# A change to a kernel

A Trainium2 kernel in Tile. Each change is traced through the code before it is run; then its result is given, and at the end why.

## The inputs

From the reference program:

~~~python
D_MODEL = 1024
BATCH = 1
SEQ = 512
DEPTH = 2
HEAD_DIM = 64
GRID_W = 64
Q_BLOCK = 128
EPS = 1e-6
NEG_BIG = -1e30
F_MIN = 1e-6
A_HEADS = 6
A_KV_HEADS = 2
ROPE_THETA = 10000.0
B_HEADS = 4
B_KEY_DIM = 64
B_CHUNK = 64
C_HEADS = 6
C_KV_HEADS = 2
C_BRANCHES = ((128, 1), (512, 4), (2048, 16))
D_FF = 2816
CONV_W = 3
A_W = A_HEADS * HEAD_DIM
B_W = B_HEADS * HEAD_DIM
B_K = B_HEADS * B_KEY_DIM
C_W = C_HEADS * HEAD_DIM
MIX_W = A_W + B_W + C_W
SPLITS = (A_W, A_KV_HEADS * HEAD_DIM, A_KV_HEADS * HEAD_DIM,
          B_K, B_K, B_K, B_W, B_W,
          C_W, C_KV_HEADS * HEAD_DIM, C_KV_HEADS * HEAD_DIM)
IN_W = sum(SPLITS)
DEPTH_2 = 1
CTX_LEN = 256
A_CHUNK = 2 * GRID_W
A_WIDTH = D_MODEL
A_GROUPS = 8
A_GROUP_DIM = A_WIDTH // A_GROUPS
GLA_HEADS = 4
GLA_DK = D_MODEL // 2
GLA_DV = D_MODEL
GLA_HEAD_K = GLA_DK // GLA_HEADS
GLA_HEAD_V = GLA_DV // GLA_HEADS
GLA_GATE_RANK = 16
GLA_TAU = 16.0
GLA_CHUNK = 64
N_EXPERTS = 16
N_EXPERT_GROUPS = 4
TOP_K = 2
def setup_inputs(seed=0):
    out = dict(first_inputs(seed))
    for name, value in second_inputs(seed + 1).items():
        if name != "x":
            out[name + "_2"] = value
    return out
def setup_inputs(seed=0):
    import zlib
    import numpy as np
    out = dict(_drawn_inputs(seed))
    spreads = {}
    factors = {'norm_g': 3.765,
     'a_q_norm': 8.0,
     'a_k_norm': 8.0,
     'b_out_norm': 5.973,
     'c_q_norm': 8.0,
     'c_k_norm': 8.0,
     'conv_b': 3.76,
     'ctx_2': 6.189,
     'c_ctx_2': 8.0,
     'b_mod_2': 3.534,
     'g_norm1_2': 8.0,
     'g_norm2_2': 38.08,
     'b_gate2_2': 6.697,
     'gla_norm_g_2': 184.089,
     'sgu_ln_g_2': 64.0,
     'sgu_ln_b_2': 143.262,
     'sgu_b_2': 64.0,
     'b_branch_2': 29.939,
     'b_router_2': 49.217,
     'g_final_2': 179.898}
    for name, (base, spread) in spreads.items():
        noise = np.random.default_rng([zlib.crc32(name.encode()), seed]).standard_normal(out[name].shape)
        drawn = base * np.exp(spread * noise) if base else spread * noise
        out[name] = __import__('jax').numpy.asarray(drawn.astype(out[name].dtype))
    for name, factor in factors.items():
        out[name] = (out[name] * factor).astype(out[name].dtype)
    return out
~~~

## The kernel

This version passes the check below. Parts that the changes do not touch are left out, as marked.

~~~python
import math
from contextlib import ExitStack, contextmanager, nullcontext
from itertools import chain
import numpy as np
import concourse.bass as bass
import concourse.tile as tile
from concourse import mybir
F32 = mybir.dt.float32
F32R = mybir.dt.float32r
I32 = mybir.dt.int32
BF16 = mybir.dt.bfloat16
AF = mybir.ActivationFunctionType
ALU = mybir.AluOpType
AX = mybir.AxisListType
PSUM = bass.MemoryType.PSUM
DRAM = bass.MemoryType.DRAM
P = 128
D = 1024
S = 512
KD = D // P
NT = S // P
# ... lines 22 to 27 left out
NCT = CTX // P
E = 16
DE = 1536
IN2 = 7200
EXTRA = 7
BLOCKS = E + EXTRA + 1
# ... lines 34 to 36 left out
def host_constants():
    out = {}
    out["c_ident"] = np.eye(P, dtype=np.float32)
    n_rows = S // 64
    row = np.repeat(np.arange(n_rows), 64).astype(np.float32)
    col = np.tile(np.arange(64), n_rows).astype(np.float32)
    inv = (np.float32(10000.0) ** (-np.arange(0, 32, 2, dtype=np.float32) / np.float32(32.0))).astype(np.float32)
    ar = (row[:, None] * inv).astype(np.float32)
    ac = (col[:, None] * inv).astype(np.float32)
    cos = np.concatenate([np.cos(ar), np.cos(ar), np.cos(ac), np.cos(ac)], axis=1)
    sin = np.concatenate([-np.sin(ar), np.sin(ar), -np.sin(ac), np.sin(ac)], axis=1)
    rope = np.stack([cos, sin], axis=1).astype(np.float32)
    out["c_rope"] = np.ascontiguousarray(rope.reshape(NT, P, 2, 64).transpose(1, 0, 2, 3))
    d = np.arange(P)[:, None] - (np.arange(896) - 384)[None, :]
    ad = np.abs(d)
    mult = ((ad <= 64).astype(np.float64) + ((ad <= 256) & (ad % 4 == 0)) + ((ad <= 1024) & (ad % 16 == 0)))
    slopes = (2.0 ** (-8.0 * np.arange(1, 7) / 6)).astype(np.float32)
    tab = np.where(mult[None] > 0, np.log(np.maximum(mult[None], 1.0)) - slopes[:, None, None].astype(np.float64) * ad[None],
                   NEG_BIG).astype(np.float32)
    out["c_bias"] = np.ascontiguousarray(tab)
    s = np.arange(P)[:, None]
    t = np.arange(P)[None, :]
    masks = []
    for h in LEVELS[1:]:
        masks.append((s // (2 * h) == t // (2 * h)) & (s // h != t // h))
    same8 = s // 8 == t // 8
    masks.append(same8 & (s <= t))
    masks.append(same8 & (s >= t))
    same64 = s // 64 == t // 64
    masks.append(same64 & (s <= t))
    masks.append(same64 & (s >= t))
    masks.append(s < t)
    out["c_mask"] = np.ascontiguousarray(np.stack(masks, axis=1).astype(np.float32))
    reset = np.ones((P, S), np.float32)
    reset[:, ::64] = 0.0
# ... lines 72 to 78 stand in the diff
    blk[64:, 1] = 1.0
    out["c_blk"] = blk
    return out
def rows(ap, n):
    return bass.AP(tensor=ap.tensor, offset=ap.offset, ap=[[P, n], [1, P]])
def bcast_rows(ap, n):
    return bass.AP(tensor=ap.tensor, offset=ap.offset, ap=[[0, P], [1, n]])
def alternate(*parts):
    parts = list(parts)
    while parts:
        parts = [p for p in parts if next(p, parts) is not parts]
class Split:
    def __init__(self, hi, lo):
        self.hi, self.lo = hi, lo
    def __getitem__(self, k):
        return Split(self.hi[k], self.lo[k])
class Kernel:
    def __init__(self, ctx, tc, aps):
        self.ctx, self.tc, self.nc, self.i = ctx, tc, tc.nc, aps
        pool = lambda name, bufs=1, **k: ctx.enter_context(tc.tile_pool(name=name, bufs=bufs, **k))
        self.main = pool("main")
        self.sm = pool("sm", 2)
        self.n = 0
        self.keep = pool("keep")
        self.table = self.hold = None
        self.hold_parts = []
        self.psum = None
        self.open_psum(("ps", 8))
# ... lines 107 to 113 stand in the diff
    def weight_pool(self, pool, un, bufs, parts=None):
        self.w, self.wp, self.un, self.wb = pool, parts or pool, un, bufs
    def raw(self):
        return self.w.tile([P, self.un], F32, tag="raw", bufs=self.wb[0], name=self.nm("raw"))
    def tmp(self):
        return self.sm.tile([P, S], F32, tag="t2", bufs=4, name=self.nm("t2"))
    def bank(self, tag="ps"):
        return self.psum.tile([P, 512], F32, tag=tag, bufs=self.banks[tag], name=self.nm(tag))
# ... lines 122 to 128 left out
    def open_work(self):
# ... lines 130 to 132 left out
        self.weight_pool(pool("w"), 1024, (4, 3))
    def close_work(self):
        self.work.close()
    def split(self, dst, src):
        self.nc.scalar.activation(dst.hi, src, AF.Copy)
        self.nc.vector.tensor_tensor(dst.lo, src, dst.hi.bitcast(F32), op=ALU.subtract)
    def mm3(self, out, l, r, start, stop):
        mm = self.nc.tensor.matmul
        mm(out, l.hi, r.hi, start=start, stop=False)
        mm(out, l.hi, r.lo, start=False, stop=False)
        mm(out, l.lo, r.hi, start=False, stop=stop)
    def unit(self, srcs, k, n):
        raw = self.raw()
        hi = self.wp.tile([P, self.un], F32R, tag="hi", bufs=self.wb[1], name=self.nm("hi"))
        lo = self.wp.tile([P, self.un], F32R, tag="lo", bufs=self.wb[1], name=self.nm("lo"))
        r3 = raw[:, :k * n].rearrange("p (k n) -> p k n", k=k)
        for c0, ap in srcs:
# ... lines 150 to 155 left out
            with self.tc.issue_after(self.hold) if self.hold is not None else nullcontext():
                self.last_load = self.nc.sync.dma_start(dst, ap).ins
        sp = Split(hi[:, :k * n], lo[:, :k * n])
        with ExitStack() as st:
            for ins in self.hold_parts.pop() if self.hold_parts else ():
                st.enter_context(self.tc.issue_after(ins))
            self.split(sp, raw[:, :k * n])
        f = lambda t: t.rearrange("p (k n) -> p k n", k=k)
        return Split(f(sp.hi), f(sp.lo))
# ... lines 165 to 167 left out
    def load_columns(self, name, aps, pool, dma):
        out, todo = [], list(aps)
        while todo:
            grp, used = [], 0
            while todo and used < P:
                ap, n = todo[0]
                m = min(n, P - used)
                grp.append((ap, m, used))
# ... lines 176 to 178 left out
                else:
                    todo[0] = (bass.AP(tensor=ap.tensor, offset=ap.offset + m * P, ap=[[1, (n - m) * P]]), n - m)
            t = pool.tile([P, P], F32, name=self.nm(name))
            for ap, m, u in grp:
                dma.dma_start(t[u:u + m, :], rows(ap, m))
            out.append((t, used))
        return out
    def columns(self, name, loaded, pool=None):
        nc = self.nc
        out = (pool or self.main).tile([P, sum(n for _, n in loaded)], F32, name=name)
# ... lines 189 to 195 left out
    def setup(self):
        nc, i = self.nc, self.i
        m = self.main
# ... lines 199 to 208 left out
    def gemv_load(self, w, c, pool):
        raws = []
        for kh in range(4):
            r = self.raw() if pool is None else pool.tile([P, 1024], F32, tag="graw", bufs=self.graws, name=self.nm("graw"))
            r3 = r.rearrange("p (k n) -> p k n", k=2)
            self.last_load = self.nc.sync.dma_start(r3, self.wview(w, 2 * kh, 2, c, 512)).ins
            raws += [r3[:, k, :] for k in range(2)]
        return raws
    def gemv(self, jobs, w, c0, n, pool=None):
        nc = self.nc
        for c in range(c0, c0 + n, 512):
            raws = self.gemv_load(w, c, pool)
            for dt, bias, dc, q in jobs:
                acc = self.tmp() if pool is None else pool.tile([P, S], F32, tag="gacc", bufs=2, name=self.nm("gacc"))
                for k, r in enumerate(raws):
# ... lines 224 to 231 left out
                cols = slice(dc + (c - c0) // P, dc + (c - c0) // P + 4)
                nc.vector.tensor_reduce(dt[:, cols], pt.rearrange("p (a b) -> p a b", a=4), axis=AX.X, op=ALU.add)
                nc.vector.tensor_tensor(dt[:, cols], dt[:, cols], bias[:, cols], op=ALU.add)
                yield
    def gemv_row(self, dt, bias, q, w, c, pool):
        nc = self.nc
        pr, pc = self.bank(), self.bank()
        for k, r in enumerate(self.gemv_load(w, c, pool)):
            nc.tensor.matmul(pr[0:1, :], self.sc[:, q + k:q + k + 1], r, start=k == 0, stop=k == 7)
        row = pool.tile([1, S], F32, tag="grow", bufs=2, name=self.nm("grow"))
        nc.scalar.activation(row, pr[0:1, :], AF.Copy)
        for j in range(4):
            nc.tensor.matmul(pc[:, j:j + 1], row[:, j * P:(j + 1) * P], self.ones[0:1, 0:1], start=True, stop=True)
        nc.vector.tensor_tensor(dt, pc[:, 0:4], bias, op=ALU.add)
    def store_x(self, k):
        self.nc.sync.dma_start(self.xD[k], self.xT[:, k, :])
    def load_x(self, pool):
        nc = self.nc
        self.xT = pool.tile([P, KD, S], F32, name="xT")
        ss, rs = (self.sm.tile([P, NT], F32, name=self.nm("ssx")) for _ in range(2))
# ... lines 252 to 254 left out
        for t in range(NT):
            sq = pool.tile([P, D], F32, tag="xsq", bufs=1, name=self.nm("xsq"))
# ... lines 257 to 266 left out
    def add_square(self, k, x=None):
# ... lines 268 to 271 left out
        else:
            sq = self.tmp()
# ... lines 274 to 278 left out
        self.nc.vector.tensor_scalar(v, src, scale, EPS, op0=ALU.mult, op1=ALU.add)
        self.nc.gpsimd.tensor_tensor(dst, v, self.half.to_broadcast([P, n]), op=ALU.pow)
    def norm_cols(self):
# ... lines 282 to 285 left out
        rs = self.sm.tile([P, NT], F32, tag="rs", name=self.nm("rs"))
# ... lines 287 to 294 left out
    def pair(self, name):
        return Split(self.hp.tile([P, KD, S], F32R, tag="hT_hi", name=self.nm(name + "_hi")),
                     self.hp.tile([P, KD, S], F32R, tag="hT_lo", name=self.nm(name + "_lo")))
    def modulated(self, a, b, rs=None, before=lambda k: None):
        nc = self.nc
        out = self.pair("hT")
        hi, lo = out.hi, out.lo
# ... lines 302 to 349 left out
        pt = self.bank()
# ... lines 351 to 380 left out
        pt = self.bank() if out is None else out
# ... lines 382 to 408 left out
    def mixers(self, l, h, units, between):
# ... lines 410 to 412 left out
        with tc.tile_pool(name=f"mx{l}", bufs=1, reuse_waits="tile") as M:
            vt = [M.tile([P, 512], F32, name=f"vt{l}_{t}") for t in range(NT)]
            with tc.tile_pool(name=f"pp{l}", bufs=1, reuse_waits="tile") as A:
# ... lines 416 to 462 left out
            with tc.tile_pool(name=f"mb{l}", bufs=1, side="right", reuse_waits="tile") as B:
                with tc.tile_pool(name=f"ma{l}", bufs=1, reuse_waits="tile") as A:
# ... lines 465 to 470 left out
    def mixer_b(self, l, B, M, sg, QQ, sil, vt, OT):
        nc = self.nc
        bank = lambda: self.bank("b")
# ... lines 474 to 483 left out
        tt = nc.vector.tensor_tensor
        gt = nc.gpsimd.tensor_tensor
        for j in range(2):
# ... lines 487 to 493 left out
            X = Xs[j]
# ... lines 495 to 516 left out
            R = {}
            for h in (32, 16, 8, 4):
                n = S // (2 * h)
                R[h] = M.tile([P, 2, n], F32, tag=f"R{h}", bufs=2, name=self.nm("R"))
# ... lines 521 to 524 left out
            for hh in range(2):
# ... lines 526 to 541 left out
                    e = B.tile([P, S], F32, tag="E", bufs=8, name=self.nm("E"))
# ... lines 543 to 555 left out
                qd = B.tile([P, S], F32, tag="E", bufs=8, name=self.nm("qd"))
                kd = B.tile([P, S], F32, tag="E", bufs=8, name=self.nm("kd"))
# ... lines 558 to 590 left out
                for n, h in enumerate((32, 16, 8)):
# ... lines 592 to 601 left out
                gt(diag, diag, w4(Z), op=ALU.add)
                ATs.append(AT)
# ... lines 604 to 610 left out
            sq = B.tile([P, S], F32, tag="arg", bufs=2, name=self.nm("osq"))
            nc.scalar.activation(sq, po, AF.Square)
            og = OT[:, 3 + j, :]
            nc.scalar.activation(og, po, AF.Copy, scale=self.g_b[l])
            pc = bank()
            for t in range(NT):
                nc.tensor.matmul(pc[:, 2 * t:2 * t + 2], sq[:, win(t)], self.blk, start=True, stop=True)
            rs = self.sm.tile([P, 2 * NT], F32, tag="rsb", name=self.nm("rsb"))
            self.rstd_cols(rs, pc[:, :2 * NT], 1.0 / 64)
            tt(og, og, self.spread(rs, "b", sq), op=ALU.mult)
# ... lines 621 to 627 left out
    def attention_tables(self, l, A, which):
        nc, i = self.nc, self.i
        g = A.tile([P, 2, 64], F32, tag="gqk", bufs=2, name=self.nm("gqk"))
        for d, n in enumerate(("q", "k")):
            nc.sync.dma_start(g[:, d, :], bcast_rows(i[f"{which}_{n}_norm"][l], 64))
# ... lines 633 to 645 left out
    def attention_prep(self, A, t, raw, g, tab, dst):
# ... lines 647 to 649 left out
        sq = y
        nc.scalar.activation(sq, raw, AF.Square)
        ss = self.sm.tile([P, 8], F32, tag="ss", name=self.nm("ss"))
        nc.vector.tensor_reduce(ss, h3(sq), axis=AX.X, op=ALU.add)
        rs = self.sm.tile([P, 8], F32, tag="rsq", name=self.nm("rsq"))
        self.rstd_cols(rs, ss, 1.0 / 64)
        nc.vector.tensor_tensor(h3(xn), h3(raw), rs[:, :, None].to_broadcast([P, 8, 64]), op=ALU.mult)
        hs = ((slice(0, 6), 6, 0), (slice(6, 8), 2, 1))
# ... lines 658 to 672 left out
        nc.scalar.activation(qs[:, :, 0, :].bitcast(F32R), y3[:, 0:6], AF.Copy)
        nc.vector.tensor_tensor(qs[:, :, 1, :].bitcast(F32R), y3[:, 0:6], qs[:, :, 0, :], op=ALU.subtract)
        nc.scalar.activation(ks[:, :, 0, 0, :].bitcast(F32R), y3[:, 6:8], AF.Copy)
        nc.vector.tensor_tensor(ks[:, :, 1, 0, :].bitcast(F32R), y3[:, 6:8], ks[:, :, 0, 0, :], op=ALU.subtract)
# ... lines 677 to 679 left out
        for c, n in ((0, 4), (4, 4), (8, 2)):
# ... lines 681 to 686 left out
            else:
                nc.scalar.activation(o, x, AF.Copy)
    def attention(self, A, which, QK, vt, OT):
        nc, i = self.nc, self.i
        rot = which == "a"
        win = lambda t: slice(t * P, (t + 1) * P)
        for p in range(3):
            heads = (2 * p, 2 * p + 1)
            bt = []
            if not rot:
                for h in heads:
                    b = A.tile([P, 896], F32, tag="bias", bufs=3, name=self.nm("bias"))
                    nc.sync.dma_start(b, i["c_bias"][h])
                    bt.append(b)
            sums = self.sm.tile([P, 2 * NT], F32, tag="sums", name=self.nm("sums"))
            po = self.bank("po")
            for t in range(NT):
                PT = A.tile([P, NT, 2, P], F32, tag="PT", bufs=3, name=self.nm("PT"))
                for n, h in enumerate(heads):
# ... lines 706 to 710 left out
                    st = self.sm.tile([P, 2], F32, tag="st", bufs=6, name=self.nm("st"))
                    pr = A.tile([P, S], F32, tag="pr", bufs=4, name=self.nm("pr"))
                    su = sums[:, 2 * t + n:2 * t + n + 1]
                    if rot:
                        nc.vector.tensor_reduce(st[:, 0:1], sc, axis=AX.X, op=ALU.max, negate=True)
                        nc.scalar.activation(pr, sc, AF.Exp, bias=st[:, 0:1], accum_out=su)
                    else:
                        o = 384 - t * P
                        nc.vector.tensor_tensor_reduce(pr, sc, bt[n][:, o:o + S], 1.0, NEG_BIG, ALU.add, ALU.max,
                                                       st[:, 1:2])
                        nc.vector.tensor_scalar(st[:, 0:1], st[:, 1:2], -1.0, None, op0=ALU.mult)
                        nc.scalar.activation(pr, pr, AF.Exp, bias=st[:, 0:1], accum_out=su)
                    pt = self.bank("pt")
# ... lines 724 to 730 stand in the diff
                for c in range(NT):
                    for n, h in enumerate(heads):
                        v0 = (0 if rot else 384) + 64 * (h // 3)
                        nc.tensor.matmul(po[64 * n:64 * n + 64, win(t)], vt[c][:, v0:v0 + 64], PT[:, c, n, :],
                                         start=c == 0, stop=c == NT - 1)
                yield
            r = self.sm.tile([P, 2 * NT], F32, tag="rsum", name=self.nm("rsum"))
            nc.vector.reciprocal(r, sums)
            dst = OT[:, (0 if rot else 5) + p, :]
            nc.scalar.activation(dst, po, AF.Copy)
            wide = A.tile([P, S], F32, tag="pr", bufs=4, name=self.nm("wide"))
            nc.vector.tensor_tensor(dst, dst, self.spread(r, "pt", wide), op=ALU.mult)
    def residual(self, k, pt, g):
        self.nc.vector.scalar_tensor_tensor(self.xT[:, k, :], pt, g[:, k:k + 1], self.xT[:, k, :],
                                            op0=ALU.mult, op1=ALU.add)
    def out_proj(self, w, h, g, pool=None):
        prev = None
        for k in range(KD):
            u = self.unit([(0, self.wview(w, 0, 8, k * P, P))], 8, P)
            if pool is None:
                self.nc.sync.dma_start(self.xT[:, k, :], self.xD[k])
            pt = self.proj_fm(u, 0, h)
            if pool is None:
                self.residual(k, pt, g)
                self.add_square(k)
# ... lines 756 to 762 stand in the diff
            prev = x
        if pool is not None:
            self.token_columns(KD - 1, prev)
    def ffn(self, l, h, g, between):
        tc, nc, i = self.tc, self.nc, self.i
        cw, cb = self.cw[l], self.cb[l]
        with tc.tile_pool(name=f"ff{l}", bufs=1, reuse_waits="tile") as F:
            f0 = 0
            for nf in (6, 6, 5, 5):
                G = Split(F.tile([P, 6, S], F32R, tag="g_hi", bufs=2, name=self.nm("g_hi")),
                          F.tile([P, 6, S], F32R, tag="g_lo", bufs=2, name=self.nm("g_lo")))
# ... lines 774 to 777 left out
                for f in range(f0, f0 + nf):
                    ab = []
                    for c in (f, NF + f):
                        pt = pts.pop(c) if c in pts else self.proj_fm(up(c), 0, h)
                        t = F.tile([P, S], F32, tag="cv", bufs=4, name=self.nm("cv"))
                        s = lambda x: x[:, c:c + 1]
                        nc.scalar.activation(t, pt, AF.Identity, bias=s(cb), scale=s(cw[1]))
# ... lines 785 to 788 left out
                        ab.append(t)
# ... lines 790 to 804 left out
    def first_block(self):
        tc, i = self.tc, self.i
        xpool = lambda l: tc.tile_pool(name=f"xp{l}", bufs=1, reuse_waits="tile")
        with tc.tile_pool(name="c1", bufs=1) as c1:
            with xpool(0) as X:
                self.open_psum(("ps", 6), ("tp", 2))
                rs = self.load_x(X)
# ... lines 812 to 828 left out
                h = self.modulated(a, m[:, 0:8], rs, columns)
# ... lines 830 to 835 left out
            for l in range(2):
# ... lines 837 to 842 left out
                with xpool(l + 1) as X:
                    self.xT = X.tile([P, KD, S], F32, name=f"xT{l}")
# ... lines 845 to 849 left out
                    with tc.tile_pool(name=f"gv{l}", bufs=1, reuse_waits="tile") as V:
# ... lines 851 to 866 left out
    def second_setup(self, pool):
        i, m = self.i, self.main
# ... lines 869 to 880 left out
    def tables(self, name):
        with self.late():
            ins = self.nc.scalar.preload_act_table_set(name)
        self.table = self.tc.keep_in_program_order(ins).ins
# ... lines 885 to 902 left out
        nc.scalar.activation(e, e, AF.Exp, scale=-1.0)
# ... lines 904 to 910 left out
    def context(self):
        tc, nc, i = self.tc, self.nc, self.i
        w = i["w_in_2"][0]
        with tc.tile_pool(name="cx", bufs=1, reuse_waits="tile") as C:
# ... lines 915 to 917 left out
            ss = self.sm.tile([P, NCT], F32, tag="ssc", name="ssc")
            rs = self.sm.tile([P, NCT], F32, tag="rsc", name="rsc")
            xs = []
            for t in range(NCT):
                x = C.tile([P, D], F32, name=f"ctx{t}")
                nc.sync.dma_start(x, i["ctx_2"][0, t * P:(t + 1) * P, :])
                sq = C.tile([P, D], F32, tag="csq", bufs=1, name=self.nm("csq"))
# ... lines 925 to 972 left out
    def gla(self, C, h, ob):
        nc, i = self.nc, self.i
        w = i["w_in_2"][0]
        tt = nc.vector.tensor_tensor
# ... lines 977 to 1011 left out
        def attend(hd, gs, q, k):
# ... lines 1013 to 1059 left out
            ss = self.sm.tile([P, NT], F32, tag="sso", name=self.nm("sso"))
            rs = self.sm.tile([P, NT], F32, tag="rso", name=self.nm("rso"))
            on = C.tile([P, NT, 256], F32, tag="on", bufs=1, name=self.nm("on"))
# ... lines 1063 to 1101 left out
    def sgu(self, h, vz, sT):
        tc, nc, i = self.tc, self.nc, self.i
        w = i["w_in_2"][0]
        with tc.tile_pool(name="sgu", bufs=1, reuse_waits="tile") as C:
# ... lines 1106 to 1119 left out
            for t in range(NT):
# ... lines 1121 to 1125 left out
                for c in range(2):
                    sq = self.tmp()
# ... lines 1128 to 1140 left out
            for g in range(8):
                pm = self.bank()
# ... lines 1143 to 1150 left out
    def second_mixer(self, h):
# ... lines 1152 to 1160 left out
        with tc.tile_pool(name="ob", bufs=1, reuse_waits="tile") as O:
            ob = O.tile([P, KD, S], F32, name="ob")
            with tc.tile_pool(name="vz", bufs=1, reuse_waits="tile") as V:
# ... lines 1164 to 1166 left out
                for j in range(KD):
# ... lines 1168 to 1170 left out
                    else:
                        nc.scalar.activation(ob[:, j, :], pt, AF.Copy)
                self.context()
                for c in range(2):
                    pts = self.proj_tm(self.chunk_units(w, [(1024 + 512 * c, 512)]), h)
                    for t in range(NT):
# ... lines 1177 to 1179 left out
                        else:
                            nc.scalar.activation(o, pts[t], AF.Copy)
# ... lines 1182 to 1186 left out
                with tc.tile_pool(name="gla", bufs=1, reuse_waits="tile") as C:
                    self.gla(C, h, ob)
                self.open_psum(("ps", 8))
                with tc.tile_pool(name="st", bufs=1, reuse_waits="tile") as T:
                    sT = pair(T, "sT")
                    self.sgu(h, vz, sT)
                    with tc.tile_pool(name="og", bufs=1, reuse_waits="tile") as G:
# ... lines 1194 to 1198 left out
                        for c in range(KD):
                            m = mT[:, c, :]
                            for j, (wb, x) in enumerate((("w_branch_a_2", sT), ("w_branch_b_2", og))):
# ... lines 1202 to 1213 left out
        self.raws = self.ctx.enter_context(tc.tile_pool(name="moe_raw", bufs=1, reuse_waits="tile"))
        with tc.tile_pool(name="x2", bufs=1, reuse_waits="tile") as R:
            self.tokens_setup(R)
            self.out_proj(i["w_out_2"][0], ms, self.mod2[:, 16:24], R)
            self.hold = self.last_load
            self.close_work()
            self.parts = self.ctx.enter_context(tc.tile_pool(name="moe_parts", bufs=1, side="right", reuse_waits="tile"))
            with tc.tile_pool(name="rt", bufs=1, reuse_waits="tile") as R:
                self.tokens(R)
    def rt(self, pool, n):
        return pool.tile([P, NT, n], F32, name=self.nm("rt"))
    def first_max(self, pool, val, n):
        nc = self.nc
        mx, ix = (pool.tile([P, NT], F32, name=self.nm("mx")) for _ in range(2))
        nc.vector.tensor_reduce(mx, val, axis=AX.X, op=ALU.max)
        eq = self.rt(pool, n)
        nc.vector.tensor_tensor(eq, val, mx[:, :, None].to_broadcast([P, NT, n]), op=ALU.is_equal)
        nc.vector.scalar_tensor_tensor(eq, eq, -64.0, self.iota64[:, None, :n].to_broadcast([P, NT, n]),
                                       op0=ALU.mult, op1=ALU.add)
        nc.vector.tensor_reduce(ix, eq, axis=AX.X, op=ALU.min)
        return mx, ix
    def route(self, pool, lg):
        nc = self.nc
        tt, ts, red, stt = (nc.vector.tensor_tensor, nc.vector.tensor_scalar, nc.vector.tensor_reduce,
                            nc.vector.scalar_tensor_tensor)
        col = lambda n=NT: pool.tile([P, n], F32, name=self.nm("rc"))
        bc = lambda a, n: a[:, :, None].to_broadcast([P, NT, n])
        per_e = lambda a: a[:, None, :].to_broadcast([P, NT, E])
        mx = col()
        red(mx, lg, axis=AX.X, op=ALU.max)
        tt(lg, lg, bc(mx, E), op=ALU.subtract)
        pr = self.rt(pool, E)
        with self.late():
            self.first_exp = nc.scalar.activation(pr, lg, AF.Exp).ins
        sm = col()
        red(sm, pr, axis=AX.X, op=ALU.add)
        nc.vector.reciprocal(sm, sm)
        tt(pr, pr, bc(sm, E), op=ALU.mult)
# ... lines 1252 to 1258 left out
        tt(gs, gs, gp, op=ALU.max)
        _, gi = self.first_max(pool, gs, 4)
        sel = self.rt(pool, E)
        tt(sel, per_e(self.grp), bc(gi, E), op=ALU.is_equal)
        tt(pr, pr, sel, op=ALU.mult)
        stt(pr, sel, -1.0, pr, op0=ALU.add, op1=ALU.add)
        m, both = [], pool.tile([P, 2, NT, E], F32, name="one_hot")
        oh = [both[:, c] for c in range(2)]
        for c in range(2):
            mm, j = self.first_max(pool, pr, E)
            o = oh[c]
            tt(o, per_e(self.iota), bc(j, E), op=ALU.is_equal)
            if c == 0:
                stt(pr, o, -4.0, pr, op0=ALU.mult, op1=ALU.add)
            m.append(mm)
        A = pool.tile([P, NT, E], BF16, name="chosen")
        tt(A, oh[0], oh[1], op=ALU.add)
# ... lines 1276 to 1283 left out
        nb, cum, d = col(E), col(E), col(E)
        ts(nb, pn[:, :E], float(P), None, op0=ALU.is_gt)
        for n in (2, 3):
            stt(nb, pn[:, :E], float(n * P), nb, op0=ALU.is_gt, op1=ALU.add)
        nc.vector.tensor_tensor_scan(cum, self.ones[:, :E], nb, 0.0, ALU.mult, ALU.add)
        tt(d, cum, nb, op=ALU.subtract)
        stt(d, d, float(P), self.past, op0=ALU.mult, op1=ALU.add)
        rank = pk[:, :NT * E].rearrange("p (t e) -> p t e", e=E)
        S1, S2 = self.rt(pool, E), self.rt(pool, E)
        tt(S1, rank, per_e(self.first), op=ALU.add)
        stt(S2, rank, float(P), per_e(d), op0=ALU.is_ge, op1=ALU.mult)
        tt(S1, S1, S2, op=ALU.add)
        q, sl, lane, block = pool.tile([P, 2, NT, E], F32, name="slot_e"), col(2 * NT), col(2 * NT), col(2 * NT)
        by = lambda a, n: a[:, :, None].to_broadcast([P, 2 * NT, n])
        tt(q, both, S1[:, None].to_broadcast([P, 2, NT, E]), op=ALU.mult)
        red(sl, q.rearrange("p c t e -> p (c t) e"), axis=AX.X, op=ALU.add)
        after = pool.tile([P, 2 * NT, BLOCKS + 1], F32, name="from_block")
# ... lines 1301 to 1328 stand in the diff
            bf = col(8)
            red(bf[:, :EXTRA], be, axis=AX.X, op=ALU.add)
# ... lines 1331 to 1338 stand in the diff
        a, b = self.main.tile([P, KD], F32, name="tok_a"), self.mod2[:, 24:32]
        nc.vector.tensor_copy(a, self.scale_col(self.g2, self.mod2[:, 32:40]))
        self.tok_a, self.tok_b = a, b
        load = lambda name, shape, src: self.nc.sync.dma_start(t := R.tile(shape, F32, name=name), src) and t
        self.wr = load("w_router", [P, KD, E], i["w_router_2"].rearrange("(k p) e -> p k e", p=P))
        br = load("b_router", [P, E], bcast_rows(i["b_router_2"], E))
        w = (E, E, E, E, BLOCKS + 1, P, 2 * NT, P)
        t = load("route", [P, sum(w)], i["c_route"])
        self.iota, self.grp, self.iota64, self.past, self.starts, self.lanes, self.ids, U = (
            t[:, sum(w[:n]):sum(w[:n + 1])] for n in range(8))
        self.first = self.starts[:, :E]
        self.earlier, self.ones16 = (R.tile([P, P], BF16, name=n) for n in ("earlier16", "ones16"))
# ... lines 1351 to 1358 left out
        self.xtok = self.keep.tile([P, NT, D], F32, tag="k", name="xtok")
        self.pl = [self.bank() for _ in range(NT)]
    def token_columns(self, k, x):
        nc = self.nc
        pt = self.bank()
        for t in range(NT):
            nc.tensor.transpose(pt[:, t * P:(t + 1) * P], x[:, t * P:(t + 1) * P], self.ident)
        nc.scalar.activation(self.xtok[:, :, k * P:(k + 1) * P], pt.rearrange("p (t c) -> p t c", t=NT), AF.Copy)
# ... lines 1367 to 1369 left out
    def tokens(self, R):
        nc = self.nc
        self.tables("exp_and_others")
        rs = self.norm_cols()
        lg = self.rt(R, E)
        for t in range(NT):
            nc.vector.scalar_tensor_tensor(lg[:, t, :], self.pl[t][:, :E], rs[:, t:t + 1], self.br,
                                           op0=ALU.mult, op1=ALU.add)
        rest = self.route(R, lg)
        tok = R.tile([P, NT, D], F32, name="tok")
        for t in range(NT):
            with self.tc.issue_after(self.first_exp):
                self.last_row = nc.scalar.activation(tok[:, t, :], self.xtok[:, t, :], AF.Copy, scale=rs[:, t:t + 1]).ins
# ... lines 1383 to 1390 left out
            nc.vector.tensor_copy(dst[:, 512 * g:512 * g + 512], pt)
    def turn(self, d, src, ab=None):
        pt = self.bank()
        for j in range(4):
            self.nc.tensor.transpose(pt[:, j * P:(j + 1) * P], src[:, j * P:(j + 1) * P], self.ident)
        p4 = pt.rearrange("p (a b) -> p a b", a=4)
        if ab is not None:
# ... lines 1398 to 1404 stand in the diff
    def take(self, pool, row, xb):
        self.nc.gpsimd.indirect_dma_start(out=xb, out_offset=None, in_=self.xs,
                                          in_offset=bass.IndirectOffsetOnAxis(ap=row, axis=0),
                                          bounds_check=S - 1, oob_is_err=False)
        xT = Split(pool.tile([P, KD, P], F32R, tag="x_hi", bufs=1, name=self.nm("x_hi")),
                   pool.tile([P, KD, P], F32R, tag="x_lo", bufs=1, name=self.nm("x_lo")))
        for g in range(2):
# ... lines 1412 to 1418 stand in the diff
            for k0 in range(0, k, 4):
                u = self.unit([(0, self.wview(w, k0, 4, c, 512))], 4, 512)
                for j in range(4):
                    self.mm3(pt, act(k0 + j), u[:, j, :], k0 + j == 0, k0 + j == k - 1)
                if k0 == 0 and early is not None:
                    early()
# ... lines 1425 to 1431 stand in the diff
            nc.scalar.activation(hg, g, AF.Silu)
            u = product(wu, x_of, KD, 512 * c)
            nc.vector.tensor_tensor(hg, u, hg, op=ALU.mult)
# ... lines 1435 to 1496 stand in the diff
    def build(self):
        tc = self.tc
        self.setup()
        self.open_work()
        h = self.first_block()
        self.second_mixer(h)
        self.experts()
        self.finish()
_INS = ['x', 'c', 'w_ada', 'b_ada', 'norm_g', 'w_in', 'a_q_norm', 'a_k_norm', 'b_lb', 'b_out_norm', 'c_q_norm',
# ... lines 1506 to 1508 left out
        'w_exp_gate_2', 'w_exp_up_2', 'w_exp_down_2', 'g_final_2']
def kernel(**inputs):
# ... lines 1511 to 1514 left out
    every = {n: np.ascontiguousarray(inputs[n]) for n in _INS}
    every.update(host_constants())
    for name, a in every.items():
        arrays[f"in_{name}_dram"] = a
        aps[name] = nc.dram_tensor(f"in_{name}_dram", a.shape, mybir.dt.from_np(a.dtype), kind="ExternalInput").ap()
    aps["out"] = nc.dram_tensor("out_0_dram", (1, S, D), F32, kind="ExternalOutput").ap()
# ... lines 1521 to 1525 left out
~~~

## The check

Each version is built for the chip and then run in the instruction-level simulator with its race detector on. The run must end, and the outputs must be finite and agree with the reference within bounds. A version can fail by a data race, a semaphore race, a deadlock, NaN or inf, wrong values, a read of memory that it has not written, or a refusal by the build. The simulator fills memory that was never written with NaN and refuses most reads of bytes that still belong to an earlier tile. Tile gives a tile its slot at its first write; tiles of one tag take their slots in the order in which the code first writes them, while other ready work may be reordered; a deadlock over slots is found when the kernel is built.

## Change 1, to the kernel above

~~~diff
--- before.py
+++ after.py
@@ -72,7 +72,8 @@
     out["c_reset"] = reset
     e = np.arange(E)
     row = np.concatenate([e, e // 4, e + 64, P * (E - 1 - e), P * np.arange(BLOCKS + 1), np.arange(P) - P])
-    ids = 1 + np.arange(2 * NT)[None, :] * P + np.arange(P)[:, None]
+    ids = 1 + (np.arange(2 * NT) % NT)[None, :] * P + np.arange(P)[:, None]
+    out["c_token"] = np.arange(S, dtype=np.float32)
     out["c_route"] = np.concatenate([np.tile(row, (P, 1)), ids, s < t], axis=1).astype(np.float32)
     blk = np.zeros((P, 2), np.float32)
     blk[:64, 0] = 1.0
@@ -107,7 +108,6 @@
         self.dr = pool("dr", 1, space=DRAM)
         self.xD = self.dr.tile([KD, P, S], F32, name="xD")
         self.xs = self.dr.tile([S, D], F32, name="xs")
-        self.ys = self.dr.tile([2 * S, D], F32, name="ys")
     def nm(self, s):
         self.n += 1
         return f"{s}_{self.n}"
@@ -724,7 +724,7 @@
                     for c in range(NT):
                         nc.tensor.transpose(pt[:, win(c)], pr[:, win(c)], self.ident)
                     x = pt.rearrange("p (c q) -> p c q", c=NT)
-                    if (2 * t + n) % 4 == 1:
+                    if (2 * t + n) % 8 == 1:
                         nc.vector.tensor_copy(PT[:, :, n, :], x)
                     else:
                         nc.scalar.activation(PT[:, :, n, :], x, AF.Copy)
@@ -756,7 +756,7 @@
                 continue
             if prev is not None:
                 self.token_columns(k - 1, prev)
-            x = pool.tile([P, S], F32, tag="x2", bufs=3, name=self.nm("x2"))
+            x = pool.tile([P, S], F32, tag="x2", bufs=5, name=self.nm("x2"))
             self.last_load = self.nc.sync.dma_start(x, self.xD[k]).ins
             self.nc.vector.scalar_tensor_tensor(x, pt, g[:, k:k + 1], x, op0=ALU.mult, op1=ALU.add)
             self.add_square(k, x)
@@ -1301,28 +1301,31 @@
         tt(after, self.starts[:, None, :].to_broadcast([P, 2 * NT, BLOCKS + 1]), by(sl, BLOCKS + 1), op=ALU.is_le)
         red(block, after, axis=AX.X, op=ALU.add)
         stt(lane, block, float(-P), sl, op0=ALU.mult, op1=ALU.add)
-        B = pool.tile([P, 2 * NT, BLOCKS], F32R, name="of_block")
-        tt(B, after[:, :, :BLOCKS], after[:, :, 1:], op=ALU.subtract)
-        tt(B, B.bitcast(F32), by(self.ids, BLOCKS), op=ALU.mult)
+        of_block, B = pool.tile([P, 2 * NT, BLOCKS], F32, name="of_block"), pool.tile([P, 2 * NT, BLOCKS], F32R, name="ids_b")
+        tt(of_block, after[:, :, :BLOCKS], after[:, :, 1:], op=ALU.subtract)
+        tt(B, of_block, by(self.ids, BLOCKS), op=ALU.mult)
         R = pool.tile([P, 2 * NT, P], F32R, name="of_lane")
-        pm = self.bank()
         for c in range(2):
             h = slice(NT * c, NT * c + NT)
             tt(R[:, h], self.lanes[:, None, :].to_broadcast([P, NT, P]), by(lane, P)[:, h], op=ALU.is_equal)
+        pm = self.bank()
         for j in range(2 * NT):
             nc.tensor.matmul(pm[:, :BLOCKS], R[:, j, :], B[:, j, :], start=j == 0, stop=j == 2 * NT - 1)
-        self.rows = self.main.tile([P, 2, BLOCKS], I32, name="rows")
-        second = col(BLOCKS)
-        ts(second, pm[:, :BLOCKS], float(S) + 0.5, float(-S), op0=ALU.is_ge, op1=ALU.mult)
-        stt(self.rows[:, 0, :], pm[:, :BLOCKS], -1.0, second, op0=ALU.add, op1=ALU.add)
-        self.last_route = ts(self.rows[:, 1, :], pm[:, :BLOCKS], -1.0, None, op0=ALU.add).ins
+        self.rows = self.main.tile([P, BLOCKS], I32, name="rows")
+        self.last_route = ts(self.rows, pm[:, :BLOCKS], -1.0, None, op0=ALU.add).ins
         def rest():
-            self.wt = [self.main.tile([P, NT], F32, name=f"wt{c}") for c in range(2)]
-            r = col()
+            self.slot = self.main.tile([P, 2, BLOCKS], F32, name="slot")
+            ts(self.slot[:, 0, :], pm[:, :BLOCKS], -1.0, None, op0=ALU.add)
+            r, w = col(), pool.tile([P, 2, NT], F32, name="weights")
             tt(r, m[0], m[1], op=ALU.add)
             nc.vector.reciprocal(r, r)
             for c in range(2):
-                tt(self.wt[c], m[c], r, op=ALU.mult)
+                tt(w[:, c], m[c], r, op=ALU.mult)
+            tt(of_block, of_block, by(w.rearrange("p c t -> p (c t)"), BLOCKS), op=ALU.mult)
+            pw = self.bank()
+            for j in range(2 * NT):
+                nc.tensor.matmul(pw[:, :BLOCKS], R[:, j, :].bitcast(F32), of_block[:, j, :], start=j == 0, stop=j == 2 * NT - 1)
+            nc.vector.tensor_copy(self.slot[:, 1, :], pw[:, :BLOCKS])
             be = pool.tile([P, EXTRA, E], F32, name="blk_e")
             tt(be, cum[:, None, :].to_broadcast([P, EXTRA, E]),
                self.iota[:, :EXTRA, None].to_broadcast([P, EXTRA, E]), op=ALU.is_le)
@@ -1331,8 +1334,8 @@
             nc.vector.tensor_copy(bf[:, EXTRA:], cum[:, E - 1:E])
             self.blocks = self.main.tile([1, 8], I32, name="blocks")
             nc.vector.tensor_copy(self.blocks, bf[0:1])
-            self.rowsD = self.dr.tile([P, 2, BLOCKS], I32, name="rowsD")
-            nc.gpsimd.dma_start(self.rowsD, self.rows)
+            self.slotD = self.dr.tile([P, 2, BLOCKS], F32, name="slotD")
+            nc.gpsimd.dma_start(self.slotD, self.slot)
         return rest
     def tokens_setup(self, R):
         nc, i = self.nc, self.i
@@ -1398,7 +1401,7 @@
             x = self.tmp().rearrange("p (a b) -> p a b", a=4)
             bc = [c[:, :, None].to_broadcast([P, 4, P]) for c in ab]
             self.nc.vector.tensor_tensor(x, p4, bc[0], op=ALU.mult)
-            self.nc.gpsimd.tensor_tensor(x, x, bc[1], op=ALU.add)
+            self.nc.vector.tensor_tensor(x, x, bc[1], op=ALU.add)
             p4 = x
         self.nc.scalar.activation(d.hi, p4, AF.Copy)
         self.nc.vector.tensor_tensor(d.lo, p4, d.hi.bitcast(F32), op=ALU.subtract)
@@ -1412,7 +1415,14 @@
             k = slice(4 * g, 4 * g + 4)
             self.turn(xT[:, k, :], xb[:, 512 * g:512 * g + 512], (self.tok_a[:, k], self.tok_b[:, k]))
         return xT
-    def expert(self, pool, xT, row, wg, wu, wd, following=lambda: None):
+    def combine(self, pool, y, hot, c):
+        for t in range(NT):
+            pt = self.bank()
+            for n, part in enumerate((y.hi, y.lo)):
+                self.nc.tensor.matmul(pt, hot[:, t * P:(t + 1) * P], part, start=n == 0, stop=n == 1)
+            x = self.xtok[:, t, 512 * c:512 * c + 512]
+            self.nc.vector.tensor_tensor(x, pt, x, op=ALU.add)
+    def expert(self, pool, xT, slot, wg, wu, wd, early=None, following=lambda: None):
         nc = self.nc
         def product(w, act, k, c, early=None):
             pt = self.bank()
@@ -1425,7 +1435,7 @@
             return pt
         x_of = lambda k: xT[:, k, :]
         h_of = lambda k: hT[k // 4][:, k % 4, :]
-        hT, early = [], None
+        hT = []
         for c in range(3):
             g = product(wg, x_of, KD, 512 * c, early)
             hg = pool.tile([P, 512], F32, tag="hg", bufs=2, name=self.nm("hg"))
@@ -1435,62 +1445,58 @@
             hT.append(Split(pool.tile([P, 4, P], F32R, tag="h_hi", bufs=4, name=self.nm("h_hi")),
                             pool.tile([P, 4, P], F32R, tag="h_lo", bufs=4, name=self.nm("h_lo"))))
             early = lambda d=hT[c], src=hg: self.turn(d, src)
-        y = pool.tile([P, D], F32, tag="y", bufs=1, name=self.nm("y"))
+        hot = pool.tile([P, S], F32R, tag="hot", bufs=1, name=self.nm("hot"))
+        nc.gpsimd.tensor_scalar(hot, self.token, slot[0], None, op0=ALU.is_equal)
         for c in range(2):
-            pt = product(wd, h_of, DE // P, 512 * c, early if c == 0 else None)
+            pt = product(wd, h_of, DE // P, 512 * c, early)
             if c == 0:
                 out = following()
-            o = slice(512 * c, 512 * c + 512)
-            nc.scalar.activation(y[:, o], pt, AF.Copy)
-            nc.gpsimd.tensor_tensor(y[:, o], y[:, o], self.gt[:, o], op=ALU.mult)
-        st = nc.gpsimd.indirect_dma_start(out=self.ys, out_offset=bass.IndirectOffsetOnAxis(ap=row, axis=0),
-                                          in_=y, in_offset=None, bounds_check=2 * S - 1, oob_is_err=False)
-        for p in self.stores:
-            self.tc.declare_no_dep(st.ins, p, reason="rows of other tokens or choices")
-        self.stores.append(st.ins)
-        return out
+            y32 = pool.tile([P, 512], F32, tag="y", bufs=2, name=self.nm("y"))
+            y = Split(pool.tile([P, 512], F32R, tag="y_hi", bufs=1, name=self.nm("y_hi")),
+                      pool.tile([P, 512], F32R, tag="y_lo", bufs=1, name=self.nm("y_lo")))
+            nc.scalar.activation(y32, pt, AF.Copy, scale=slot[1])
+            nc.gpsimd.tensor_tensor(y32, y32, self.gt[:, 512 * c:512 * c + 512], op=ALU.mult)
+            nc.scalar.activation(y.hi, y32, AF.Copy)
+            nc.gpsimd.tensor_tensor(y.lo, y32, y.hi.bitcast(F32), op=ALU.subtract)
+            early = lambda y=y, c=c: self.combine(pool, y, hot, c)
+        return early, out
     def experts(self):
         tc, nc, i = self.tc, self.nc, self.i
         wg, wu, wd = (i[n][0] for n in ("w_exp_gate_2", "w_exp_up_2", "w_exp_down_2"))
         with tc.tile_pool(name="moe", bufs=1, reuse_waits="tile") as M:
-            self.weight_pool(self.raws, 2048, (11, 3), self.parts)
+            self.weight_pool(self.raws, 2048, (7, 4), self.parts)
             self.gt = M.tile([P, D], F32, name="gt2")
             self.row_of(self.gt, self.mod2[:, 40:48])
+            self.token = M.tile([P, S], F32, name="token")
+            nc.scalar.dma_start(self.token, bcast_rows(i["c_token"], S))
             self.hold_parts = [(self.last_route, self.last_row)] * 3
             xb = M.tile([P, D], F32, name="xb")
             nc.gpsimd.memset(xb, 0.0)
-            self.stores = []
-            take = lambda e: self.take(M, self.rows[:, 0, e:e + 1], xb)
-            xT = take(0)
+            take = lambda e: self.take(M, self.rows[:, e:e + 1], xb)
+            xT, left = take(0), None
             for e in range(E):
-                xT = self.expert(M, xT, self.rows[:, 1, e:e + 1], wg[e], wu[e], wd[e],
-                                 lambda: take(e + 1) if e + 1 < E else None)
+                left, xT = self.expert(M, xT, [self.slot[:, n, e:e + 1] for n in range(2)], wg[e], wu[e], wd[e], left,
+                                       lambda: take(e + 1) if e + 1 < E else None)
                 self.hold = None
+            left()
             n = nc.values_load(self.blocks[0:1, EXTRA:EXTRA + 1], min_val=0, max_val=EXTRA)
             with tc.For_i(0, n, 1) as b:
-                self.stores = []
                 e = nc.values_load(self.blocks[0:1, bass.ds(b, 1)], min_val=0, max_val=E - 1)
                 f = lambda w: w[bass.ds(e, 1)].rearrange("o k n -> (o k) n")
-                r = M.tile([P, 2, 1], I32, name="more_rows")
-                nc.sync.dma_start(r, self.rowsD[:, :, bass.ds(b + E, 1)])
-                self.expert(M, self.take(M, r[:, 0, :], xb), r[:, 1, :], f(wg), f(wu), f(wd))
+                slot, row = M.tile([P, 2, 1], F32, name="more_slot"), M.tile([P, 1], I32, name="more_rows")
+                nc.sync.dma_start(slot, self.slotD[:, :, bass.ds(b + E, 1)])
+                nc.vector.tensor_copy(row, slot[:, 0, :])
+                self.expert(M, self.take(M, row, xb), [slot[:, n, :] for n in range(2)], f(wg), f(wu), f(wd))[0]()
     def finish(self):
         tc, nc, i = self.tc, self.nc, self.i
         with tc.tile_pool(name="fin", bufs=1, reuse_waits="tile") as F:
             gf = F.tile([P, D], F32, name="g_final")
             nc.sync.dma_start(gf, bcast_rows(i["g_final_2"], D))
             for t in range(NT):
-                y = []
-                for c in range(2):
-                    r = F.tile([P, D], F32, tag=f"yr{c}", bufs=NT, name=self.nm("yr"))
-                    nc.sync.dma_start(r, self.ys[S * c + t * P:S * c + (t + 1) * P, :])
-                    y.append(r)
-                x = self.xtok[:, t, :]
-                for c in range(2):
-                    nc.vector.scalar_tensor_tensor(x, y[c], self.wt[c][:, t:t + 1], x, op0=ALU.mult, op1=ALU.add)
+                x, sq = self.xtok[:, t, :], F.tile([P, D], F32, tag="sq", bufs=2, name=self.nm("sq"))
                 ss = self.sm.tile([P, 1], F32, tag="ssf", name=self.nm("ssf"))
                 rs = self.sm.tile([P, 1], F32, tag="rsf", name=self.nm("rsf"))
-                nc.scalar.activation(y[1], x, AF.Square, accum_out=ss)
+                nc.scalar.activation(sq, x, AF.Square, accum_out=ss)
                 self.rstd_cols(rs, ss, 1.0 / D)
                 nc.vector.scalar_tensor_tensor(x, x, rs, gf, op0=ALU.mult, op1=ALU.mult)
                 nc.sync.dma_start(i["out"][0, t * P:(t + 1) * P, :], x)
~~~

### Trace

1. The hunks, in order.
- `ids` becomes token+1 for both choices (1..512). New DRAM input `c_token` = 0..511.
- DRAM tile `ys` is removed.
- Attention: the `PT` copy goes to VectorE when `(2t+n) % 8 == 1`, else to ScalarE.
- Tag `x2` goes from 3 to 5 bufs.
- `route`: `of_block` (F32) is split from `B` (F32R). `pm` is taken later. `rows` becomes [P, BLOCKS] I32. New: `slot` [P,2,BLOCKS], `weights`, bank `pw`, `slotD`.
- `turn`: the add moves from GpSimd to VectorE.
- New `combine`: two matmuls per `ps` bank, then an add into `xtok`.
- `expert`: new tags `hot`, `y_hi`, `y_lo`; `y` becomes [P,512]×2. The scatter is dropped, and `early` carries across experts.
- `experts`: `raw` 11→7, `hi`/`lo` 3→4, new tile `token`, new `more_slot` in the loop.
- `finish`: the `ys` reads go, and tag `sq` arrives.

2. Attention. `2t+n` runs 0..7, so only value 1 stays on VectorE and 5 moves to ScalarE. Both engines read PSUM `pt` and write SBUF, so every `PT[:, :, n, :]` is still written once.

3. `x2` grows by 2 × 2 KiB = 4 KiB, and more slots only loosen waits. In `turn`, the add reads SBUF `x` and `bc[1]`, both starting at partition 0, which is legal on VectorE.

4. Routing values. BLOCKS = 16+7+1 = 24. `pm[lane, block]` sums `R[:, j, lane] * of_block * ids` over 8 matmuls. One (token, choice) pair fills each slot, so a filled slot holds token+1 and an empty one holds 0.
- `rows` = pm−1 is the token or −1. The old line gave id−1−512 for a second choice, which is the same token.
- `slot[:,0]` = pm−1 in F32. `slot[:,1]` = `pw` is the weight `m[c]/(m0+m1)`, and 0 for empty slots. The order `(c t)` of `w` matches `sl`, reduced from `"p c t e -> p (c t) e"`.
- `pw` is a full group, with `start=j == 0` and `stop` at j=7, and both operands are F32 views.
- `of_block` is read for `B` before `rest` scales it in place, a write-after-read on one tile that Tile orders.

5. Does `pm` survive until `rest` reads it? It is a live `ps` tile (8 slots) and is released only after that read. Meanwhile `pl` (4 banks) has been read into `lg`, so `pw` finds a slot. The call of `rest()` is in lines left out. It must already precede `experts`, since `self.blocks` is made there, so `self.slot` exists when `experts` slices it.

6. `hot` is `is_equal(token, slot[0])` on GpSimd with SBUF operands only and a [P,1] fp32 pointer scalar. `token` is loaded by `dma_start(self.token, bcast_rows(i["c_token"], S))` before the first read, and `c_token` reaches `aps` through `every.update(host_constants())`. `hot[lane, tok]` = 1 where the lane holds the token. A value of −1 matches nothing. In `combine`, `lhsT = hot[:, t*P:(t+1)*P]` gives out[token, col] = sum over lanes, 128×512 fp32, which is one bank. Both operands are F32R. GpSimd writing an F32R tile (`hot`, `y.lo`) has no twin in the printed code, and the Trainium skill does not say whether it is allowed; this stays a build risk.

7. Can empty lanes carry NaN into `0 * y`? `nc.gpsimd.memset(xb, 0.0)` writes all of `xb`, and skipped gather rows keep zeros or an earlier token. `y32` is finite and scaled by weight 0, so no NaN arises.

8. One-slot tags across experts, in code order:
- e=0: gate and up for c=0..2; `hot(0)`; down c=0 (early = turn of `hT[2]`); `following()`; `y(0,0)`; down c=1 runs `combine(y(0,0))` after k0=0; then `y(0,1)` is written, and its slot's readers are already traced.
- e=1: gate c=0 runs `left` = `combine(y(0,1), hot(0), 1)`; then `hot(1)` is written, after the last reader of `hot(0)`.
- e=15: `left()` runs before the loop. In the loop `early=None`, and `[0]()` finishes the second half inside the body.

`hot` is a local of each `expert` call, so the lambda binds the right tile. `hot(1)` waits only on matmuls traced earlier, so no cycle forms. `x_hi` for e+1 is written in `following()`, after the last up product has read `x_hi` of e.

9. PSUM during `combine`. The open product bank `pt` is live, and each `t` takes a bank, two matmuls and one add that frees it. At down c=1, the c=0 bank is freed by `y32`. The open product bank and one `combine` hold at most 1+4 banks, within 8. The Trainium skill, "PSUM — Partial Sum Buffer", states that `first_mm` clears bits only in the bank holding the output. The `start=n == 0` of `combine` therefore leaves the open group alone. The add takes a single PSUM input, `pt`.

10. Weight slots. `raw` is freed by `split`. A `hi`/`lo` unit is freed after its 12 matmuls, and `early()` comes after them. `combine` needs no weight slot, so 7 and 4 slots rotate freely. The `hold_parts` delay of 3 splits waits on `last_route` and `last_row`, neither of which needs a weight slot.

11. Space per partition.
- `moe_raw`: 88→56 KiB (−32).
- `moe_parts`: 2×3×8 = 48 → 64 KiB (+16).
- `moe`: `y` stays 4 KiB; `y_hi`, `y_lo`, `hot` and `token` add 8 KiB.
- Net −8 KiB in the expert phase. The `x2` phase is −32+4.
- `rt` adds 8×24×4 = 768 B plus 32 B.
- `fin` drops 2×4×4 = 32 KiB and adds 8.

No phase grows.

12. Values. The old result was x + w·(gt·expert). The new one adds hot^T·(hi+lo) of w·gt·expert into `xtok`, which is the same sum, with 0/1 entries exact. A token appears at most once per block. The extra blocks use column b+E of `slotD`, with b+E ≤ 22 < 24, and `row` is cast exactly from F32.

13. Removed waits. `finish` used to wait on the `ys` stores, and it now reads `xtok`, written by the `combine` adds on the same tile. Does an add overwrite `xtok` before `tok` is made from it? `activation(tok[:, t, :], self.xtok[:, t, :], ...)` is traced earlier, and every `combine` also depends on the gather from `xs`. The `declare_no_dep` exemptions vanish with the scatter. `sq` is only written. `slotD` is written by DMA before the loop reads it, as one tracked DRAM tile.

14. Weighing. No slot cycle, unwritten read or index fault follows from the printed lines. The riskiest new access is the deferred read of `hot` and `y(e,1)` on one-slot tags. It is closed by `g = product(wg, x_of, KD, 512 * c, early)`, which runs before the next `hot` write. The open risks are a build refusal of the GpSimd F32R writes or of the F32 view of `R` in a matmul. The forecast is a pass.

Verdict before the run: it passes the check (chance of passing: 66 in 100).

### Result

The version passed the check.

## Why change 1 passed

A near version deadlocked:

~~~text
DeadlockException: Deadlock detected!
Tile raw_4568_23929 (needed by I-23873, BassTileLoopBlock from kernel.py::1485) is waiting for a slot of tag 'raw' of pool 'moe_raw' (bufs=9); only 1 of that tag's slots is held (by raw_4560_23857), but this control-flow block can't start until as many are free as its body uses.
If the tiles on a line above must be live at the same time, raise bufs= for their tag or give some of them another tag.
  line 1527, in kernel: with tile.TileContext(nc, schedule_with_timeline_sim=True) as tc:
~~~

From that version to this one (the hunks that bear on the fault; 2 others are left out):

~~~diff
--- before.py
+++ after.py
@@ -1465,5 +1465,5 @@
         wg, wu, wd = (i[n][0] for n in ("w_exp_gate_2", "w_exp_up_2", "w_exp_down_2"))
         with tc.tile_pool(name="moe", bufs=1, reuse_waits="tile") as M:
-            self.weight_pool(self.raws, 2048, (9, 3), self.parts)
+            self.weight_pool(self.raws, 2048, (7, 4), self.parts)
             self.gt = M.tile([P, D], F32, name="gt2")
             self.row_of(self.gt, self.mod2[:, 40:48])
@@ -1480,6 +1480,4 @@
                 self.hold = None
             left()
-            self.g_final = self.raw()[:, :D]
-            nc.sync.dma_start(self.g_final, bcast_rows(i["g_final_2"], D))
             n = nc.values_load(self.blocks[0:1, EXTRA:EXTRA + 1], min_val=0, max_val=EXTRA)
             with tc.For_i(0, n, 1) as b:
@@ -1493,4 +1491,6 @@
         tc, nc, i = self.tc, self.nc, self.i
         with tc.tile_pool(name="fin", bufs=1, reuse_waits="tile") as F:
+            gf = F.tile([P, D], F32, name="g_final")
+            nc.sync.dma_start(gf, bcast_rows(i["g_final_2"], D))
             for t in range(NT):
                 x, sq = self.xtok[:, t, :], F.tile([P, D], F32, tag="sq", bufs=2, name=self.nm("sq"))
@@ -1499,5 +1499,5 @@
                 nc.scalar.activation(sq, x, AF.Square, accum_out=ss)
                 self.rstd_cols(rs, ss, 1.0 / D)
-                nc.vector.scalar_tensor_tensor(x, x, rs, self.g_final, op0=ALU.mult, op1=ALU.mult)
+                nc.vector.scalar_tensor_tensor(x, x, rs, gf, op0=ALU.mult, op1=ALU.mult)
                 nc.sync.dma_start(i["out"][0, t * P:(t + 1) * P, :], x)
     def build(self):
~~~

The most fragile place is the tag `raw` at the entry of `tc.For_i(0, n, 1)`. By the message, a control-flow block cannot start until as many slots of a tag are free as its body uses. The body calls `expert` once: 2 units for each of 6 gate and up products, plus 3 for each of 2 down products, gives 18 `raw` tiles. That is more than 9 or 7, and the message shows that 8 free slots of 9 were not enough: the body needs every slot.

The near version wrote `self.g_final = self.raw()[:, :D]` just before the loop and read it only in `finish`, after the loop. That tile is `raw_4560_23857`. By the printed code, `nm` next numbers `x_hi`, `x_lo`, a bank and a `t2` for each of the two `turn` calls, and the product's bank, so the body's first `raw` tile comes 8 later, as the waiting `raw_4568_23929` does. It held 1 of the 9 slots across the block. The loop waited for the slot, and the slot's reader waited for the loop. Tile found this while building, so no program existed.

This version keeps `gf = F.tile([P, D], F32, name="g_final")` in the pool `fin`, as the kernel before the change did. Every `raw` tile in the expert phase then comes from `unit` and is released after `split`. `left()` also finishes the pending `combine` before the loop, so the one-slot tags `hot`, `y_hi` and `y_lo` are free at entry. By the rule in the message, the smaller count of 7 slots is not the cure; `g_final` in `raw` with 7 slots is not run.

The trace in hindsight. Steps 8 and 10 decided it: `left()` runs before the loop, and `split` frees each `raw`. Neither step stated the loop-entry rule from the message, though together they show no such tile held across `For_i`.

Step 11 does not show "No phase grows", and its count is incomplete: pool `rt` gains 768 + 32 B but loses the 96 B of `second`, which the step missed, and `main` trades `rows` 192 B and `wt` 64 B for `rows` 96 B and `slot` 192 B, a gain of 32 B. The "−32" credited to the `x2` phase was a guess about when `moe_raw` is sized. Step 5 rested on the left-out call of `rest()`.

The result settles that the build and simulator accept the GpSimd F32R writes and the F32 view of `R`; their behaviour on a chip is not run.

To carry over. When a change moves tiles or alters `bufs` around a `tc.For_i` block, list each tag that the body uses and check that any tile of that tag that is written before the loop and read after it, and that the body itself does not use, still leaves free the slots that the body needs.
